# A change to a kernel

A Trainium2 kernel in Tile. Each change is traced through the code before it is run; then its result is given, and at the end why.

## The inputs

From the reference program:

~~~python
D_MODEL = 1024
BATCH = 1
SEQ = 256
DEPTH = 1
RET_WIDTH = D_MODEL
RET_HEADS = 8
RET_HEAD_DIM = RET_WIDTH // RET_HEADS
RET_CHUNK = 128
ROPE_BASE = 10000.0
LRU_WIDTH = D_MODEL
LRU_BLOCKS = 8
LRU_BLOCK_DIM = LRU_WIDTH // LRU_BLOCKS
LRU_C = 8.0
CONV_WIDTH = 4
MIX_WIDTH = RET_WIDTH + LRU_WIDTH
IN_SPLITS = (RET_WIDTH, 2 * RET_WIDTH, 3 * RET_WIDTH, 4 * RET_WIDTH, 4 * RET_WIDTH + LRU_WIDTH)
IN_WIDTH = 4 * RET_WIDTH + 2 * LRU_WIDTH
NORM_EPS = 1e-6
D_MIX = D_MODEL
HEAD_DIM = 64
ATTN_WIDTH = D_MIX // 2
CONV_WIDTH_2 = D_MIX // 4
POOL_WIDTH = D_MIX - ATTN_WIDTH - CONV_WIDTH_2
N_ATTN_HEADS = ATTN_WIDTH // HEAD_DIM
POOL_WINDOWS = (2, 4, 8, 16)
N_POOL_GROUPS = len(POOL_WINDOWS)
POOL_GROUP = POOL_WIDTH // N_POOL_GROUPS
CONV_K = 3
MOBA_BLOCK = 256
MOBA_TOP_K = 3
NUM_BUCKETS = 32
MAX_DISTANCE = 1024
D_FF = ((8 * D_MODEL // 3 + 255) // 256) * 256
IN_COLS = 3 * ATTN_WIDTH + 3 * CONV_WIDTH_2 + POOL_WIDTH
DEEPNORM_ALPHA = (2.0 * DEPTH) ** 0.25
def setup_inputs(seed=0):
    out = dict(first_inputs(seed))
    for name, value in second_inputs(seed + 1).items():
        if name != "x":
            out[name + "_2"] = value
    for name, value in third_inputs(seed + 2).items():
        if name != "x":
            out[name + "_3"] = value
    return out
def setup_inputs(seed=0):
    import zlib
    import numpy as np
    out = dict(_drawn_inputs(seed))
    spreads = {}
    factors = {'conv_b': 3.721,
     'gate_a_b': 8.0,
     'gate_x_b': 8.0,
     'mem_norm_3': 8.0,
     'ffn1_norm_3': 5.315,
     'xattn_norm_3': 8.0,
     'ffn2_norm_3': 5.523,
     'rwkv_w1_3': 8.0,
     'rwkv_w2_3': 8.0,
     'rwkv_a0_3': 6.872,
     'rwkv_k_k_3': 8.0,
     'rwkv_k_a_3': 5.341,
     'rwkv_ln_w_3': 6.423,
     'rwkv_ln_b_3': 8.0,
     'gmlp_v_norm_3': 33.467,
     'gmlp_b_s_3': 5.336}
    for name, (base, spread) in spreads.items():
        noise = np.random.default_rng([zlib.crc32(name.encode()), seed]).standard_normal(out[name].shape)
        drawn = base * np.exp(spread * noise) if base else spread * noise
        out[name] = __import__('jax').numpy.asarray(drawn.astype(out[name].dtype))
    for name, factor in factors.items():
        out[name] = (out[name] * factor).astype(out[name].dtype)
    return out
~~~

## The kernel

This version passes the check below. Parts that the changes do not touch are left out, as marked.

~~~python
import math
from contextlib import ExitStack
import numpy as np
import concourse.bass as bass
import concourse.tile as tile
from concourse import mybir
from concourse._compat import with_exitstack
F32 = mybir.dt.float32
R32 = mybir.dt.float32r
F16 = mybir.dt.float16
I32 = mybir.dt.int32
AF = mybir.ActivationFunctionType
ALU = mybir.AluOpType
AX = mybir.AxisListType
P = 128
T = 256
# ... lines 17 to 62 left out
def _rope():
    inv = 10000.0 ** (-np.arange(0, P, 2, dtype=np.float64) / P)
    ang = np.arange(T, dtype=np.float64)[None, :] * inv[:, None]
# ... lines 66 to 86 left out
def _pool_counts():
    pos = np.arange(1, T + 1, dtype=np.float32)
    rows = [np.repeat((np.float32(1) / np.minimum(pos, np.float32(w)))[None], 64, 0) for w in (2, 4, 8, 16)]
    a = np.concatenate(rows).reshape(2, P, T).transpose(1, 0, 2)
# ... lines 91 to 113 left out
def blocks_of(i):
    w = {}
    a = i["w_in"]
    for n, key in enumerate(("in_q", "in_k", "in_v", "in_gr", "in_x", "in_gl")):
        part = a[:, n * D:(n + 1) * D]
        w[key] = _groups(part) if key == "in_v" else _tiles(part)
# ... lines 120 to 162 left out
def arrays_of(i):
# ... lines 164 to 166 left out
    out["vecs"] = np.ascontiguousarray(np.concatenate([_vec(i[n]) for n, _ in VECS], 1))
# ... lines 168 to 186 left out
class Block:
# ... lines 188 to 195 left out
    def both(self, s):
        h, o = divmod(s.start, WB // 2)
        return self.parts[h][:, :, o:o + s.stop - s.start]
class Pair:
# ... lines 200 to 206 left out
    def hi(self, k, n=None, i=0):
        k, o = divmod(k, 4)
        return self.parts[k][:, o if n is None else slice(o, o + n), i]
# ... lines 210 to 213 left out
class Net:
# ... lines 215 to 236 left out
        self.pre, self.post, self.raws, self.wait = [], [], 2, False
        self.sent, self.clock, self.queue, self.idle = {0: 0.0}, 0.0, 0.0, 1.0
    def nm(self, s):
        self.n += 1
        return f"{s}_{self.n}"
# ... lines 242 to 258 left out
    def psum(self, tag="d", bufs=4, cols=512):
        return self.pp.tile([P, cols], F32, tag=tag, name=self.nm("ps" + tag), bufs=bufs)
# ... lines 261 to 288 left out
        self.later(1, f, post=True)
    def chain(self, *fs):
        for i, f in enumerate(fs):
            self.later(i + 1, f)
    def later(self, n, f, post=False):
        (self.post if post else self.pre).append([n, f])
# ... lines 295 to 309 left out
    def _dma(self, chunks=1):
        key, j = self.plan[self.dma_i]
        t = self.slot([P, WB])
        n = WB // chunks
        for c in range(chunks):
            self.nc.sync.dma_start(t[:, c * n:(c + 1) * n], self.io["w_" + key][j][:, c * n:(c + 1) * n])
# ... lines 316 to 321 left out
    def _split(self):
# ... lines 323 to 327 left out
        s = slice(part * WB // 2, (part + 1) * WB // 2)
# ... lines 329 to 367 left out
    def take(self, key, hold=False, both=True):
        i = self.take_i
        assert self.plan[i][0] == key, (self.plan[i], key)
        if not hold:
            self.done()
        self._need(i, int(both))
# ... lines 374 to 395 left out
    def mul(self, out, w, x, k, first, last, wide=False):
        mm = self.nc.tensor.matmul
        self.clock += 0.43 if len(w) == 1 else 0.3 if wide else 0.32
        self.idle = 0.0
        if len(w) == 1:
            mm(out[:, :T], w[0], x[:, k], start=first, stop=last)
            return
        if wide:
            mm(out, w[0], x.two(k), start=first, stop=False)
        else:
            mm(out[:, :T], w[0], x.hi(k), start=first, stop=False)
            mm(out[:, :T], w[0], x.lo(k), start=False, stop=False)
        mm(out[:, :T], w[1], x.hi(k), start=False, stop=last)
    def mul_tok(self, out, x, k, t, block, s, first, last):
        mm = self.nc.tensor.matmul
# ... lines 411 to 413 left out
        ts = slice(t * P, (t + 1) * P)
        if block.whole is not None:
            mm(out, x[:, k, ts], block[s][0], start=first, stop=last)
            return
        hi, lo = x.hi(k)[:, ts], x.lo(k)[:, ts]
        if wide:
            w = block[s]
            mm(out, hi, w[0], start=first, stop=False)
            mm(out, hi, w[1], start=False, stop=False)
            mm(out, lo, w[0], start=False, stop=last)
        else:
            mm(out, hi, block.both(s), start=first, stop=False)
            mm(out[:, :T], lo, block[s][0], start=False, stop=last)
    def linear(self, key, x, kt, mt, evict, drain=True, late=None, extra=None, before=None, spare=2, wide=False):
        n0 = {8: 4, 16: 2}.get(kt, 0) if late is None else late
        extra = extra or (1 if kt > 8 else 4)
        if n0:
            blocks = [self.take(key, hold=b > 0) for b in range(n0 * kt // 16)]
            ps = [self.psum("xd"[m >= spare]) for m in range(n0)]
            for k in range(kt):
                if before:
                    before(k)
                for m in range(n0):
                    b, j = divmod(m * kt + k, 16)
                    s = slice(j * P, (j + 1) * P)
# ... lines 439 to 447 left out
        for m in range(n0, mt):
            ps = self.psum()
            for k in range(kt):
                j = m * kt + k
                if j % 16 == 0:
                    block = self.take(key, both=False)
                elif j % 16 == 8:
                    self.second()
                s = slice((j % 16) * P, (j % 16 + 1) * P)
# ... lines 457 to 466 left out
            if m < mt - 1:
                for _ in range(n):
# ... lines 469 to 474 left out
            if m == mt - 1:
                for _ in range(n):
# ... lines 477 to 482 left out
    def linear_tok(self, key, x, ng, evict, drain=True, every=2, late=False, extra=False):
        held = []
        for g in range(ng):
            ps = [self.psum() for _ in range(2)]
            for k in range(KD):
                if k % 4 == 0:
                    block = self.take(key, both=False)
                elif k % 4 == 2:
                    self.second()
                s = slice(k % 4 * 512, (k % 4 + 1) * 512)
# ... lines 493 to 522 left out
    def rms_start(self, gname, g0=0, halves=True, final=False, want="rows"):
# ... lines 524 to 549 left out
    def rms_stats(self, st, at=2, short=False):
        if st["want"] != "rows":
# ... lines 552 to 561 left out
            if at:
                self.later(at, cols)
# ... lines 564 to 567 left out
            at += 2
# ... lines 569 to 584 left out
        if at:
            self.later(at, run)
# ... lines 587 to 591 left out
        ps = self.psum("x")
# ... lines 593 to 596 left out
    def setup(self):
# ... lines 598 to 600 left out
        ps = self.psum("x")
        for _ in range(self.WARM):
# ... lines 603 to 607 left out
        key, j = self.plan[0]
        self.raw[0] = self.slot([P, WB])
        tiles = lambda a: a.rearrange("p (m k c) -> p m k c", m=2, k=KD)
        for a, b in self.STEPS:
            nc.sync.dma_start(xf[:, a * T:b * T], io["x0"][:, a * T:b * T])
            nc.sync.dma_start(tiles(self.raw[0])[:, :, a:b], tiles(io["w_" + key][j])[:, :, a:b])
# ... lines 614 to 622 left out
        for _ in range(2):
            self._dma()
        self.ident, self.mean = misc[:, :P], misc[:, P:]
        self.one = self.const([P, 1], tag="one")
        nc.gpsimd.memset(self.one, 1.0)
        self.act(self.one, self.one)
    def block1(self):
# ... lines 630 to 660 left out
        self.hl[0].parts = [self.slot([P, 2, WB // 2], R32) for _ in range(2)]
        for a, b in self.STEPS:
            for k in range(a, b):
                self.split(x[:, k], xp.hi(k), xp.lo(k), self.col("norm_in_g", k))
            for m, t in enumerate(self.hl[0].parts):
                s = slice(a * P, b * P)
# ... lines 667 to 698 left out
        def ev_x(m, ps):
# ... lines 700 to 702 left out
            for j, ps in held:
                nc.vector.tensor_mul(xr[:, j], ps[:, :T], r)
                at = 2 if m > 4 else 1 + j // 2
                self.later(at, lambda j=j: last(j))
                self.later(at + 1, lambda j=j: taps(j))
                self.later(at + 2, lambda j=j: gate(j))
# ... lines 709 to 746 left out
        for n, at in enumerate((7, 9, 11, 14, 16, 19, 21, 23)):
            self.later(at, lambda n=n: scan(n))
# ... lines 749 to 788 left out
        def attend(h, pt):
# ... lines 790 to 794 left out
            at = lambda t: room[1][:, t, h * P:(h + 1) * P]
            def copy():
                for t in range(2):
                    self.act(at(t), po[:, t * P:(t + 1) * P], accum_out=mu[:, 2 * h + t:2 * h + t + 1])
                self.ts(mu[:, 2 * h:2 * h + 2], mu[:, 2 * h:2 * h + 2], -1.0 / P)
            def squares():
                for t in range(2):
                    i = 2 * h + t
                    self.act(self.tmp("t")[:, :P], at(t), AF.Square, bias=mu[:, i:i + 1], accum_out=gv[:, i:i + 1])
# ... lines 804 to 826 left out
        def gate_out(k, ps, other):
# ... lines 828 to 830 left out
            def silu():
                o[0] = other()
                self.act(g, g, AF.Silu)
            def out():
                nc.vector.tensor_mul(g, o[0], g)
                self.split(g, yp.hi(k), yp.lo(k), lazy=True)
# ... lines 837 to 861 left out
    def ln_finish(self, st, gname, bname, nxt=None, units=(2, 2, 2)):
# ... lines 863 to 867 left out
        ps = self.psum("x")
# ... lines 869 to 881 left out
        ps = self.psum("x")
# ... lines 883 to 909 left out
        self.rms_stats(nxt, at=3)
    def mem_start(self):
# ... lines 912 to 916 left out
        def end():
            self.drop(m)
            r = self.rms_stats(st, at=0)
# ... lines 920 to 925 left out
        self.later(8, end, post=True)
        self.mem_dram = self.pd.tile([2, P, WB], F32, name="mem_dram", tag="mem_dram")
        self.fill_n = 0
    def fill(self, n=1):
        out = []
        x = self.mem["xp"]
        for u in range(self.fill_n, self.fill_n + n):
# ... lines 933 to 939 left out
            if u < 8:
                for k in range(KD):
                    s = slice((u % 2 * 8 + k) * P, (u % 2 * 8 + k + 1) * P)
                    self.mul(ps, self.mem_w[s], x, k, k == 0, k == KD - 1, wide=True)
                out.append(lambda u=u, ps=ps: self.merge(self.mem_k[:, u], ps))
            else:
                g, t = divmod(u - 8, 2)
                for k in range(KD):
                    self.mul_tok(ps, x, k, t, self.mem_w, slice(k * 256, (k + 1) * 256), k == 0, k == KD - 1)
# ... lines 949 to 966 left out
    def mem_load(self):
        self.mem_k, self.mem_v = self.slot([P, KD, T]), self.slot([P, 2, D])
        for i, t in enumerate((self.mem_k, self.mem_v)):
# ... lines 970 to 975 left out
        row = self.tmp("e", 512, bufs=4)[:8, :384]
# ... lines 977 to 983 left out
    def block2(self, st):
# ... lines 985 to 1004 left out
        v, at = vat[:, :2], vat[:, 2:]
# ... lines 1006 to 1009 left out
        S = self.tmp("asum", [P, 8, 2], bufs=1)
        mx = self.tmp("amax", [P, 8, 2], bufs=1)
        def soft(h):
            s = slice(64 * (h % 2), 64 * (h % 2) + 64)
# ... lines 1014 to 1017 left out
            parts = ((0, slice(0, P)), (1, slice(P, 384)))
# ... lines 1019 to 1035 left out
        def attend(h, e):
# ... lines 1037 to 1041 left out
            def out():
                for t in range(2):
                    self.act(at[:, t, h * 64:(h + 1) * 64], po[:, t * 64:(t + 1) * 64], scale=S[:, h, t:t + 1])
# ... lines 1045 to 1047 left out
        def turned(m):
            pt = self.psum("x")
            for t in range(2):
                nc.tensor.transpose(pt[:, t * P:(t + 1) * P], at[:, t, m * P:(m + 1) * P], self.ident)
# ... lines 1052 to 1158 left out
    def swiglu(self, st, f, l, nxt):
# ... lines 1160 to 1163 left out
        rows = {}
        def ev(g, t, ps):
            s = rows[g, t] = self.tmp("t")
# ... lines 1167 to 1176 left out
        def turn(g):
# ... lines 1178 to 1182 left out
            for i in range(2):
                for t in range(2):
                    nc.tensor.transpose(pt[:, i * T + t * P:i * T + (t + 1) * P], rows[g, t][:, i * P:(i + 1) * P],
                                        self.ident)
            both = pt.rearrange("p (i t) -> p i t", i=2)
            hi, lo = hp.hi(m, 2), hp.lo(m, 2)
            rest = lambda: nc.vector.tensor_sub(lo, both, hi.bitcast(F32))
            if g < KF // 2 - 1:
                self.soon(lambda: nc.scalar.copy(hi, both))
                self.later(1, rest)
            else:
                nc.scalar.copy(hi, both)
# ... lines 1195 to 1205 left out
    def xattn(self, st, l, nxt):
# ... lines 1207 to 1210 left out
        S = self.tmp("xs", [P, 4, 2], bufs=1)
# ... lines 1212 to 1215 left out
        def soft(h):
# ... lines 1217 to 1227 left out
            def expo():
                for t in range(2):
                    s = slice(t * T, (t + 1) * T)
                    self.act(e[:, s], ps[:, s], AF.Exp, scale=rc16[:, t:t + 1], bias=mx[:, h, t:t + 1],
                             accum_out=S[:, h, t:t + 1])
            def scale():
                nc.vector.reciprocal(S[:, h], S[:, h])
                for t in range(2):
                    s = slice(t * T, (t + 1) * T)
# ... lines 1237 to 1274 left out
    def gmlp(self, st, nxt):
# ... lines 1276 to 1281 left out
        v = [self.slot([P, 2 * D]) for _ in range(2)]
# ... lines 1283 to 1303 left out
        def mix(m, u):
            pv = self.psum("x")
            for c in range(2):
                nc.tensor.matmul(pv[:, c * P:(c + 1) * P], v[c][:, m * P:(m + 1) * P], ws[:, m], start=True, stop=True)
            t = self.tmp("t")
            def out():
                self.stt(t.rearrange("p (c t) -> p c t", c=2), pv[:, :T].rearrange("p (c t) -> p c t", c=2),
                         self.col("gmlp_v_norm_3", m), bs[:, m:m + 1].to_broadcast([P, 2, P]), ALU.mult, ALU.add)
                nc.vector.tensor_mul(t, t, u)
                self.split(t, yp.hi(m), yp.lo(m), lazy=True)
# ... lines 1314 to 1329 left out
    def rwkv(self, st, nxt):
        nc, io, x, r = self.nc, self.io, self.x, st["r"]
        mm, mul, add = nc.tensor.matmul, ALU.mult, ALU.add
# ... lines 1333 to 1344 left out
        wl = [self.slot([P, WB]) for _ in range(3)]
        for t, n in zip(wl, ("lora1", "lora2", "lora3")):
            nc.sync.dma_start(t[:, :io[n].shape[1]], io[n])
        h, dx = self.slot([P, KD, T]), self.slot([P, KD, T])
        parts = lambda key: self.slot([P, KD, T]) if key in self.WHOLE else Pair(self, KD)
# ... lines 1350 to 1373 left out
        def inputs(k):
# ... lines 1375 to 1382 left out
            ts[k] = [self.tmp("t") for _ in range(3)]
            for u, i in zip(ts[k], (1, 4, 5)):
# ... lines 1385 to 1387 left out
        self.keep, self.wait = 2, True
# ... lines 1389 to 1398 left out
        def room():
            BK.extend(self.slot([P, 4, 2, 4, 64]) for _ in range(2))
# ... lines 1401 to 1406 left out
        psl, sums = [], []
# ... lines 1408 to 1410 left out
        def lora(k):
            if k == 0:
                psl.extend(self.psum("x") for _ in range(2))
            for n, (t, w, c) in enumerate(zip(ts.pop(k), (c1[:, k, :64], c1[:, k, 64:], g1[:, k]), (0, 64, P))):
                for s in range(2):
                    mm(psl[s][:, c:c + w.shape[1]], t[:, s * P:(s + 1) * P], w, start=k == n == 0, stop=k == 7,
                       skip_group_check=True)
# ... lines 1418 to 1430 left out
        def turn():
            pt = [self.psum("x") for _ in range(2)]
            for n, (c, w) in enumerate(((0, P), (P, P), (T, 32))):
# ... lines 1434 to 1441 left out
        def total(i, m, t, sl):
            if i == m == 0:
                sums.append(self.psum("x"))
            for s in range(2):
                c = i * 32 + s * 16 + 2 * m
                mm(sums[0][:, c:c + 2], t[:, s * P:(s + 1) * P], sl, start=True, stop=True)
        sqs = []
        def ev_k(m, ps):
            if m % 2 == 0:
                sqs.append(self.tmp("e", 512, bufs=4))
            sq = sqs[-1][:, m % 2 * T:m % 2 * T + T]
            nc.scalar.copy(outer(BK, m), q4(ps[:, :T]))
            self.act(inner(BK, m), q4(ps[:, :T]), scale=self.col("rwkv_k_k_3", m))
            self.act(sq, ps[:, :T], AF.Square, scale=self.col("rwkv_k_k_3", m))
            self.later(1, lambda: total(0, m, sq, sel))
        def norms(f):
            nv, n_, na = (nn[:, i, :, 8 * f:8 * f + 8] for i in range(3))
            self.ts(nv, sums[0][:, :32].rearrange("p (s h) -> p s h", s=2)[:, :, 8 * f:8 * f + 8], 1e-24, None, ALU.max)
            self.rsqrt(n_, nv, na)
            self.later(1, lambda: turn_norms(f))
        def turn_norms(f):
            ps = self.psum("x")
            for s in range(2):
                nc.tensor.transpose(ps[:8, s * P:(s + 1) * P], nn[:, 1, s, 8 * f:8 * f + 8], self.ident)
            self.soon(lambda: nc.scalar.copy(nt[:8, f], ps[:8, :T]))
        self.later(5, lambda: norms(0), post=True)
        self.later(9, lambda: norms(1), post=True)
        def lora2(m):
            ps, pa = self.psum("x"), self.psum("x")
            s = slice(1024 + m * P, 1024 + (m + 1) * P)
            mm(ps[:, :T], wl[0][:64, s], tw[:64, 0], start=True, stop=True)
            mm(pa[:, :T], wl[0][64:, s], tw[64:, 0], start=True, stop=True)
            ring = late[0]
            L, ta, ka = self.tmp("t"), ring[:, m % 3], ring[:, 3 + m % 5]
            kr, beta = outer(BK, m), inner(BK, m)
            ip = pe = None
            p4 = lambda i: pe[:, :, i:i + 64].rearrange("p (c e) s -> p c e s", e=2)
            def acts():
                self.act(L, ps[:, :T], AF.Tanh, scale=0.5, bias=w0h[:, m:m + 1])
                self.act(ta, pa[:, :T], AF.Tanh, scale=0.5, bias=a0h[:, m:m + 1])
                self.act(ka, ta, scale=kah[:, m:m + 1], bias=kb[:, m:m + 1])
                self.act(L, L, bias=self.one)
            def scan():
                nc.vector.tensor_tensor_scan(L, reset, L, 0.0, op0=mul, op1=add)
                nc.vector.tensor_mul(q4(ka), kr, q4(ka))
            def exps():
                nonlocal ip, pe
                ip, pe = self.tmp("t"), self.tmp("e", 512, bufs=4)[:, :260].rearrange("p (c s) -> p c s", c=4)
                nb = self.psum("x")
                mm(nb[:, :T], heads[:, m % 4], nt[:, m // 4], start=True, stop=True)
                self.soon(lambda: nc.vector.tensor_mul(beta, beta, q4(nb[:, :T])))
                nc.gpsimd.memset(pe[:, :, 0:1], 1.0)
                self.act(ip, L, AF.Exp, scale=NDEC / 2)
                self.act(pe[:, :, 1:], L.rearrange("p (c s) -> p c s", c=4), AF.Exp, scale=-NDEC / 2)
            def inverses():
                nc.vector.tensor_mul(kr, q4(ka), q4(ip))
                self.stt(ip, ta, 1.0, ip, add, mul)
            def scaled():
                nc.vector.tensor_mul(inner(AR, m), beta, p4(0))
                self.stt(beta, q4(ip), 0.5, beta, mul, mul)
                nc.gpsimd.tensor_copy(pend[:, m], pe[:, :, 64])
            def with_r():
                rho = outer(AR, m)
                nc.vector.tensor_mul(q4(ka), rho, q4(ka))
                nc.vector.tensor_mul(rho, rho, p4(1))
                self.later(1, lambda: total(1, m, ka, selr[:, m]))
                if m < 6:
                    self.later(1, lambda: self.mid.append(lambda: gram(m)))
                else:
                    self.later(1, lambda: gram(m))
            self.soon(acts)
            self.chain(scan, exps, inverses, scaled)
            late_r[m] = with_r
        def gates(m):
            ps = self.psum("x")
            for i in range(2):
                s, o = slice((m + i) * P, (m + i + 1) * P), ps[:, i * T:(i + 1) * T]
                mm(o, wl[1][:, s], tw[:, 1], start=True, stop=False)
                mm(o, wl[1][:, 1024 + (m + i) * P:1024 + (m + i + 1) * P], tw[:, 2], start=False, stop=True)
            nc.scalar.copy(flat(g[:, m:m + 2]), ps)
        G, BT = [], []
        Gh = lambda hd: G[hd // 4][:, hd % 4]
        def gram(m):
            if m % 2 == 0:
# ... lines 1526 to 1536 stand in the diff
            if m % 2:
                send(m // 2)
            if m == 7:
                fetch()
        def by_tokens(m):
            if m % 4 == 0:
                BT.append(self.slot([P, 4, 4, P]))
            bk = BK[m // 4][:, m % 4].rearrange("p c (e q) s -> p (c e) (q s)", e=2)
            t = self.tmp("e", 512, bufs=4)
            nc.vector.tensor_mul(t.rearrange("p (c s) -> p c s", c=4), bk, pend[:, m, :, None].to_broadcast([P, 4, P]))
            def turn():
                pt = self.psum("x")
                for c in range(4):
                    nc.tensor.transpose(pt[:, c * P:(c + 1) * P], t[:, c * P:(c + 1) * P], self.ident)
                nc.scalar.copy(flat(BT[m // 4][:, m % 4]), pt)
                if m % 4 == 3:
                    self.drop(BK[m // 4])
            self.later(1, turn)
        blk = [slice(32 * i, 32 * i + 32) for i in range(4)]
        copies = [nc.scalar.copy, nc.vector.tensor_copy]
        dram = [self.pd.tile([P, 32, 32], F32, name=n, tag=n) for n in ("low_dram", "inv_dram")]
        sq = lambda a: a.rearrange("p (s t) -> p s t", s=32)
        def send(i):
            gq = G[i].rearrange("p h (c e) t -> p h c e t", e=2)
            for n, s in enumerate(blk):
                o = 32 * n + 8 * i
                nc.sync.dma_start(dram[0][o:o + 8].rearrange("q s t -> s q t"), gq[s, :, :, 1 - n // 2, s])
        def fetch():
            uy.append(self.slot([P, WB]))
            nc.sync.dma_start(sq(uy[0][:, :1024]), dram[0])
            y = uy[0][:, 1024:]
            nc.gpsimd.memset(y, 0.0)
            nc.gpsimd.memset(y[:, ::33], 1.0)
        def column(s):
            u, y = sq(uy[0][:, :1024]), sq(uy[0][:, 1024:])
            j, t = s + 1, 31 - s
            w = self.tmp("t")[:, :j * t].rearrange("p (j t) -> p j t", j=j)
            nc.vector.tensor_mul(w, u[:, s:j, j:].to_broadcast([P, j, t]), y[:, :j, s:j].to_broadcast([P, j, t]))
            nc.vector.tensor_sub(y[:, :j, j:], y[:, :j, j:], w)
        def gather():
            inv.append(self.slot([P, 32, 64]))
            nc.gpsimd.memset(flat(inv[0]), 0.0)
            nc.sync.dma_start(dram[1], sq(uy[0][:, 1024:]))
            for n in (0, 2, 1, 3):
                s = blk[n]
                nc.sync.dma_start(inv[0][s, :, blk[n % 2]], dram[1][s].rearrange("q j t -> j q t"))
        uy, inv = [], []
        def beside(i):
            X = sq(uy[0][:, :1024])
            ps = {}
            at = lambda p: slice(p * 32, (p + 1) * 32)
            def across():
                ps[0] = self.psum("x")
                for p in range(8):
                    hd, cp = divmod(8 * i + p, 2)
                    for n, c in ((0, 2 * cp + 1), (2, 2 * cp)):
                        mm(ps[0][blk[n + 1], at(p)], Gh(hd)[blk[n], c, blk[n + 1]], X[blk[n], 8 * i + p],
                           start=True, stop=True)
                for n in (0, 2):
                    copies[n // 2](flat(X[blk[n + 1], 8 * i:8 * i + 8]), ps[0][blk[n + 1], :T])
            def corner():
                ps[0] = self.psum("x")
                for p in range(8):
                    for n in (0, 2):
                        mm(ps[0][blk[n], at(p)], X[blk[n + 1], 8 * i + p], inv[0][blk[n + 1], 8 * i + p, blk[1]],
                           start=True, stop=True)
                for n in (0, 2):
                    self.ts(inv[0][blk[n], 8 * i:8 * i + 8, blk[1]], ps[0][blk[n], :T].rearrange("p (a c) -> p a c", c=32), -1.0)
            return across, corner
        def zipped(steps, n):
            def run():
                for f in steps[:n]:
                    f()
                del steps[:n]
                if steps:
                    self.later(1, run)
            self.later(1, run)
        AR, late, late_r = [], [], {}
        def room_r():
            xr.append(parts("rw_r"))
            late.append(self.slot([P, KD, T]))
            self.keep = 1
        self.later(5, room_r)
        for k in range(KD):
            self.later(5 + k // 3, lambda k=k: mixed(0, k, xr[0]))
        for m in range(8):
            self.later(m + 5, lambda m=m: lora2(m))
        self.linear("rw_k", xk, KD, 8, ev_k, drain=False, late=4, before=before)
        self.done()
        self.drop(xk)
        AR.extend(self.slot([P, 4, 2, 4, 64]) for _ in range(2))
        xv = dx if "rw_v" in self.WHOLE else parts("rw_v")
        for k in range(KD):
            self.later(1 + k // 2, lambda k=k: mixed(3, k, xv))
        def mixes_end():
            self.drop(h, *[] if xv is dx else [dx])
            self.keep = 3
        self.later(4, mixes_end)
        self.later(5, lambda: self.drop(wl[0]))
        self.keep, self.raws = 1, 1
        def ev_r(m, ps):
            nc.scalar.copy(outer(AR, m), q4(ps[:, :T]))
            self.soon(late_r[m])
        self.linear("rw_r", xr[0], KD, 8, ev_r, drain=False, late=0)
# ... lines 1641 to 1649 stand in the diff
        def ev_v(gr, t, ps):
            for e in range(2):
                s = slice(64 * e, 64 * e + 64)
                nc.scalar.copy(SV[t][s, e, gr * 512:(gr + 1) * 512], ps[s])
        self.keep, self.raws, self.limit = 0, 2, self.take_i + 4
        self.linear_tok("rw_v", xv, 2, ev_v, drain=False, every=1)
        self.done()
        self.drop(xv)
        nc.vector.tensor_copy(nn[:, 3], sums[0][:, 32:64].rearrange("p (s h) -> p s h", s=2))
        bonus = nn[:, 3]
        self.drain()
        self.drop(cst)
        work = self.slot([P, WB])
        Rs = work[:, :1024].rearrange("p (f m i) -> p f m i", f=2, m=8)
        ST = work[:, 1024:1536].rearrange("p (m i) -> p m i", m=8)
        SD = work[:, 1536:].rearrange("p (m i) -> p m i", m=8)
        yt = self.slot([P, 2, D])
        bst = self.tmp("bst2", [P, 16, 6], bufs=1)
        bag = self.tmp("bag2", [P, 32, 2], bufs=1)
        gn = self.tmp("gn", [P, 3, 32], bufs=1)
        m4 = lambda a: a.rearrange("p (m i) -> p m i", m=4)
        rows = [(slice(64 * e, 64 * e + 64), slice(64 - 64 * e, P - 64 * e)) for e in (0, 1, 0, 1)]
        svf = lambda c: SV[c // 2][:, c % 2].rearrange("p (m f i) -> p m f i", m=8, f=2)
# ... lines 1673 to 1730 stand in the diff
            s = slice(16 * t, 16 * t + 16)
            def stats(i):
                for hd in range(4 * i, 4 * i + 4):
                    nc.vector.bn_stats(bst[:, hd], y[:, hd])
                for hd in range(4 * i, 4 * i + 4):
                    nc.vector.bn_aggr(bag[:, t * 16 + hd], bst[:, hd])
            def factor():
                self.ts(gn[:, 0, s], bag[:, s, 1], 64e-5, None, add)
                self.rsqrt(gn[:, 1, s], gn[:, 0, s], gn[:, 2, s])
            def apply(q):
                hs, s = slice(8 * q, 8 * q + 8), slice(t * 16 + 8 * q, t * 16 + 8 * q + 8)
                nc.vector.tensor_sub(y[:, hs], y[:, hs], bag[:, s, 0:1].to_broadcast([P, 8, 64]))
                nc.vector.tensor_mul(y[:, hs], y[:, hs], gn[:, 1, s, None].to_broadcast([P, 8, 64]))
            return [lambda i=i: stats(i) for i in range(4)] + [factor] + [lambda q=q: apply(q) for q in range(2)]
        def bonuses(q, t):
            for e in range(2):
                p, hs = slice(64 * e, 64 * e + 64), slice(8 * q, 8 * q + 8)
                sv = SV[t][p, e].rearrange("p (h i) -> p h i", h=16)[:, hs]
                nc.vector.tensor_mul(bv[p, t].rearrange("p (h i) -> p h i", h=16)[:, hs], sv,
                                     bonus[p, t, hs, None].to_broadcast([64, 8, 64]))
        def gated(m, t):
            pt, o = self.psum("x"), slice(t * P, (t + 1) * P)
            for n, src in enumerate((yt, bv)):
                nc.tensor.transpose(pt[:, n * P:(n + 1) * P], src[:, t, m * P:(m + 1) * P], self.ident)
            def out():
                self.act(yo[:, m, o], pt[:, :P], scale=self.col("rwkv_ln_w_3", m), bias=self.col("rwkv_ln_b_3", m))
# ... lines 1757 to 1765 stand in the diff
        self.drop(*wl[1:])
        for i in range(0, 32, 8):
            for n in (0, 2):
                nc.vector.transpose(uy[0][blk[n], 32 * i:32 * i + 256], inv[0][blk[n], i:i + 8, blk[0]])
        steps = [beside(i) for i in range(4)]
        for n in range(2):
            for st in steps:
                st[n]()
        self.drop(*uy)
        bv, yo = self.slot([P, 2, D]), self.slot([P, KD, T])
        self.limit = None
        for q in range(2):
# ... lines 1778 to 1789 stand in the diff
                        self.tock()
                        self.pump()
        blocks = []
        steps = normal(1)
        def half(m, t):
            ps, o = self.psum(), slice(t * P, (t + 1) * P)
            for k in range(KD):
                j = m % 2 * KD + k
                mm(ps[:, :P], blocks[m // 2][j * P:(j + 1) * P][0], yo[:, k, o], start=k == 0, stop=k == KD - 1)
            def evict():
                nc.vector.tensor_add(x[:, m, o], ps[:, :P], x[:, m, o])
                if t:
                    self.rms_feed(nx, m, x[:, m])
            self.later(1 + 2 * (1 - t), evict)
        nx = None
        for m in range(8):
            self.tick()
            if m % 2 == 0:
                blocks.append(self.take("rw_o", hold=True))
            half(m, 0)
            self.pump()
            for f in steps[m:m + 1 + (m == 5)] if m < 6 else []:
                f()
            if m in (5, 6):
                for i in range(4):
                    gated(4 * (m - 5) + i, 1)
                    self.tock()
            if m == 6:
                self.drop(work, *inv, *SV, *G, *BT, *AR)
                nx = nxt()
        for m in range(8):
            self.tick()
            half(m, 1)
            self.tock()
            if m % 2:
                self.drop(*self.cur.pop(0).parts)
            self.pump()
        self.drain()
        self.drop(yt, bv, g, yo)
        self.mem_load()
        self.rms_stats(nx)
        return nx
    def final(self, st):
        self.drain()
        for k, n in ((0, 1), (1, 1), (2, 2), (4, 2), (6, 2)):
            xg = st["xg"][:, k:k + n]
            self.nc.vector.tensor_mul(xg, xg, st["r"][:, None].to_broadcast([P, n, T]))
            self.nc.sync.dma_start(self.io["out"][:, k * T:(k + n) * T], xg.rearrange("p k t -> p (k t)"))
    def store(self):
        self.nc.sync.dma_start(self.io["out"], self.x.rearrange("p k t -> p (k t)"))
def program(tc, io, plan, dev=None):
    with ExitStack() as ctx:
        net = Net(ctx, tc, io, plan)
        ctx.enter_context(tc.manual_schedule())
        net.setup()
        def begin(*a, **kw):
            st = net.rms_start(*a, **kw)
            for k in range(KD):
                net.rms_feed(st, k, net.x[:, k], lazy=False)
            net.rms_stats(st)
            return st
        start = lambda *a, **kw: lambda: net.rms_start(*a, **kw)
        if dev == "b1":
            st = net.block1()
            net.drain()
            for k in range(KD):
                net.stt(net.x[:, k], net.x[:, k], net.col("norm_out_g", k), st["r"], ALU.mult, ALU.mult)
            net.store()
        elif dev == "b12":
            net.block2(net.block1())
            net.store()
        elif dev == "ffn":
            st = net.swiglu(begin("ffn1_norm_3"), "ffn1", 0, start("mix_norm_3", halves=False))
            net.store()
        elif dev == "rwkv":
            net.mem_start()
            net.drain()
            for _ in range(12):
                net.fill()[0]()
            net.mem_keys_end()
# ... lines 1870 to 1872 left out
        elif dev == "xat":
            net.mem_start()
            net.drain()
            for _ in range(16):
# ... lines 1877 to 1886 left out
        else:
            st = net.block2(net.block1())
            for l in range(2):
                st = net.swiglu(st, "ffn1", l, start("mix_norm_3", 8 * l, halves=l == 1, want="both" if l else "rows"))
# ... lines 1891 to 1908 left out
~~~

## The check

Each version is built for the chip and then run in the instruction-level simulator with its race detector on. The run must end, and the outputs must be finite and agree with the reference within bounds. A version can fail by a data race, a semaphore race, a deadlock, NaN or inf, wrong values, a read of memory that it has not written, or a refusal by the build. The simulator fills memory that was never written with NaN and refuses most reads of bytes that still belong to an earlier tile. Tile gives a tile its slot at its first write; tiles of one tag take their slots in the order in which the code first writes them, while other ready work may be reordered; a deadlock over slots is found when the kernel is built.

## Change 1, to the kernel above

~~~diff
--- before.py
+++ after.py
@@ -1526,11 +1526,12 @@
                 G.append(self.slot([P, 4, 4, P]))
                 self.keep = max(self.keep - 1, 0)
             ar, bk = (b[m // 4][:, m % 4].rearrange("p c (e q) s -> p (c e) (q s)", e=2) for b in (AR, BK))
-            for hd in range(2):
-                ps = self.psum("xd"[m < 5])
-                s = slice(64 * hd, 64 * hd + 64)
-                for c in range(4):
+            ps2 = [self.psum("xd"[m < 5]) for _ in range(2)]
+            for c in range(4):
+                for hd, ps in enumerate(ps2):
+                    s = slice(64 * hd, 64 * hd + 64)
                     mm(ps[:, c * P:(c + 1) * P], bk[s, c], ar[s, c], start=True, stop=True)
+            for hd, ps in enumerate(ps2):
                 nc.vector.tensor_mul(Gh(2 * m + hd).rearrange("p (a e) c -> p a e c", e=2),
                                      ps.rearrange("p (a e c) -> p a e c", a=2, e=2),
                                      gmask[:, None].to_broadcast([P, 2, 2, P]))
@@ -1641,9 +1642,6 @@
         self.drop(*xr)
         SV = [self.slot([P, 2, D]) for _ in range(2)]
         self.later(2, lambda: self.drop(*late))
-        for t in range(2):
-            for e in range(2):
-                nc.gpsimd.memset(SV[t][64 - 64 * e:P - 64 * e, e], 0.0)
         for m in range(8):
             self.later(2 + m // 4, lambda m=m: by_tokens(m))
         self.later(3, lambda: zipped([lambda s=s: column(s) for s in range(31)] + [gather], 4))
@@ -1673,58 +1671,56 @@
         key = [slice(64 * f, 64 * f + 64) for f in range(2)]
         def chain(q):
             ms, mq = range(4 * q, 4 * q + 4), slice(4 * q, 4 * q + 4)
-            R, Y = [None, None], [None, None]
-            at = lambda m: slice((m - 4 * q) * 64, (m - 4 * q + 1) * 64)
-            def state(out, c, k, first):
-                for m in ms:
-                    for f in range(2):
-                        mm(out[f][:, at(m)], AR[q][key[f], m % 4, c // 2, k], ST[key[f], m], start=first and m == ms[0],
-                           stop=True, skip_group_check=True)
+            R = lambda c, f: m4(banks[f][rows[c][1], q * T:(q + 1) * T])
+            Y = lambda c, f: m4(banks[2 + f][rows[c][0], q * T:(q + 1) * T])
+            pairs = [(m, f) for m in ms for f in range(2)]
+            first = lambda m: m == 0
+            def state(out, c, k, fresh):
+                for m, f in pairs:
+                    mm(out(c, f)[:, m - ms[0]], AR[q][key[f], m % 4, c // 2, k], ST[key[f], m],
+                       start=fresh and first(m), stop=True, skip_group_check=True)
             def direct(c):
-                a0 = 64 - 64 * (c % 2)
-                for f in range(2):
-                    ps = self.psum("d")
-                    R[f], Y[f] = ps[:, :T], ps[:, T:]
-                    for m in ms:
-                        mm(R[f][rows[c][1], at(m)], Gh(2 * m + f)[:, c, a0:a0 + 64], svf(c)[:, m, f],
-                           start=m == ms[0], stop=c == 0, skip_group_check=True)
+                pv, a0 = rows[c][0], 64 - 64 * (c % 2)
+                return [lambda m=m, f=f: mm(R(c, f)[:, m - ms[0]], Gh(2 * m + f)[pv, c, a0:a0 + 64], svf(c)[pv, m, f],
+                                            start=first(m), stop=c == 0, skip_group_check=True) for m, f in pairs]
             def right(c):
                 pb = rows[c][1]
                 if c:
-                    state([t[pb] for t in R], c, 2 * (c % 2) + 1 - c % 2, False)
+                    state(R, c, 2 * (c % 2) + 1 - c % 2, False)
                 for f in range(2):
-                    copies[f](Rs[pb, f, mq], m4(R[f][pb]))
+                    copies[f](Rs[pb, f, mq], R(c, f))
             def solve(c):
                 e = c % 2
                 pv, pb = rows[c]
                 ps = self.psum("x")
-                for f in range(2):
-                    for m in ms:
-                        o = f * T + (m - 4 * q) * 64
-                        mm(ps[pb, o:o + 64], inv[0][pb, 4 * m + 2 * f + c // 2], Rs[pb, f, m], start=True, stop=True)
+                other = direct(c + 2) if c < 2 else []
+                for i, (m, f) in enumerate(pairs):
+                    o = f * T + (m - ms[0]) * 64
+                    mm(ps[pb, o:o + 64], inv[0][pb, 4 * m + 2 * f + c // 2], Rs[pb, f, m], start=True, stop=True)
+                    for g in other[i:i + 1]:
+                        g()
                 self.act(svf(c)[pb, mq, 0], m4(ps[pb, :T]), scale=-1.0)
                 self.ts(svf(c)[pb, mq, 1], m4(ps[pb, T:]), -1.0)
                 if c:
-                    state([t[pv] for t in Y], c, 2 * e + e, True)
+                    state(Y, c, 2 * e + e, True)
             def step(c):
                 if c < 3:
                     ps = self.psum("x")
-                    for m in ms:
-                        for f in range(2):
-                            mm(ps[key[f], at(m)], BT[q][:, m % 4, c, key[f]], svf(c)[:, m, f], start=True, stop=True)
+                    for m, f in pairs:
+                        o = (m - ms[0]) * 64
+                        mm(ps[key[f], o:o + 64], BT[q][:, m % 4, c, key[f]], svf(c)[:, m, f], start=True, stop=True)
                     if c:
                         nc.vector.tensor_mul(SD[:, mq], ST[:, mq], pend[:, mq, c:c + 1].to_broadcast([P, 4, 64]))
                         nc.vector.tensor_add(ST[:, mq], SD[:, mq], m4(ps[:, :T]))
                     else:
                         nc.vector.tensor_copy(ST[:, mq], m4(ps[:, :T]))
                 r0 = 64 * (c % 2)
-                for f in range(2):
-                    for m in ms:
-                        mm(Y[f][rows[c][0], at(m)], Gh(2 * m + f)[:, c, r0:r0 + 64], svf(c)[:, m, f],
-                           start=c == 0 and m == ms[0], stop=True, skip_group_check=True)
+                for m, f in pairs:
+                    mm(Y(c, f)[:, m - ms[0]], Gh(2 * m + f)[:, c, r0:r0 + 64], svf(c)[:, m, f],
+                       start=c == 0 and first(m), stop=True, skip_group_check=True)
                 y4 = yt[:, c // 2].rearrange("p (m f i) -> p m f i", m=8, f=2)
                 for f in range(2):
-                    copies[f](y4[rows[c][0], mq, f], m4(Y[f][rows[c][0]]))
+                    copies[f](y4[rows[c][0], mq, f], Y(c, f))
             return direct, right, solve, step
         def normal(t):
             y = yt[:, t].rearrange("p (h i) -> p h i", h=16)
@@ -1757,9 +1753,12 @@
                 nc.vector.tensor_add(yo[:, m, o], yo[:, m, o], pt[:, P:T])
                 nc.vector.tensor_mul(yo[:, m, o], yo[:, m, o], g[:, m, o])
             self.soon(out)
+        banks = [self.psum("d") for _ in range(4)]
         chains = [chain(q) for q in range(2)]
         for direct, _, _, _ in chains:
-            direct(0)
+            for both in zip(direct(0), direct(1)):
+                for f in both:
+                    f()
         g = self.slot([P, KD, T])
         for m in range(0, 8, 2):
             gates(m)
@@ -1778,12 +1777,12 @@
             for t in range(2):
                 self.later(2 + 4 * q + 2 * t, lambda q=q, t=t: bonuses(q, t))
         for i, f in enumerate(normal(0)):
-            self.later(15 + i, f)
+            self.later(13 + i // 2, f)
         for m in range(8):
-            self.later(22 + m, lambda m=m: gated(m, 0))
+            self.later(17 + m, lambda m=m: gated(m, 0))
         for c in range(4):
             for f in range(4):
-                if f or c:
+                if f:
                     for ch in chains:
                         self.tick()
                         ch[f](c)
~~~

### Trace

1. The hunks, in order.
- `gram`: two PSUM tiles `ps2` of tag "x" or "d" live together; matmuls alternate `hd`; multiplies follow.
- The four `gpsimd.memset` on `SV[t]` are removed.
- `chain`: `R` and `Y` become views of four fixed `banks`, columns `q * T:(q + 1) * T`; `first` is `m == 0`; `direct` returns closures contracting over `pv` only; `solve` interleaves `direct(c + 2)`.
- `banks` takes four "d" tiles; `direct(0)` and `direct(1)` are issued zipped.
- Delays of `normal(0)` and `gated` shrink; `if f:` drops `direct` from the loop.

2. `gram`. `hd = 0` reads partitions 0-63 and `hd = 1` reads 64-127, so these are two row tiles. Does one bank receive both? No: `ps2[0]` and `ps2[1]` are separate live tiles. Every matmul has `start=True, stop=True` on its own 128 columns, so cleared bits cost nothing.

3. Removed memsets. They zeroed `SV[t][64:128, 0]` and `SV[t][0:64, 1]`. `ev_v` writes `SV[t][s, e]` with `s = 64e:64e+64`. So `svf(c)` holds values on `pv = rows[c][0]`, and its `pb` half is now unwritten until `solve(c)`.
- `direct` reads `svf(c)[pv, m, f]`, written by `ev_v`.
- `solve(c)` writes `svf(c)[pb, mq, 0]` and `[pb, mq, 1]`, the whole `pb` half for that chain's four `m`.
- `step(c)` reads `svf(c)[:, m, f]` on 128 partitions, after `solve(c)` of the same chain.
- `bonuses` reads `SV[t][p, e]` with `p = 64e:64e+64`, the `ev_v` half.
Each read has a writer ahead of it. The zero half contributed nothing to the old `direct`, so the 64-row contraction gives the same product. Tile derives waits from access history.

4. Geometry. For c = 0, 2: `pv = 0:64`, `pb = 64:128`, `a0 = 64`. For c = 1, 3: `pv = 64:128`, `pb = 0:64`, `a0 = 0`. `R(0, f)` and `R(2, f)` share `banks[f]` partitions 64-127; `R(1, f)` and `R(3, f)` share partitions 0-63. Chain 0 has columns 0-255 with m = 0..3, chain 1 has columns 256-511 with m = 4..7. `first(m)` is true only in chain 0. The Trainium skill, PSUM — Partial Sum Buffer, states that a first matmul clears the written-bits of the whole 2 KiB bank on the quadrants it writes, and that a later matmul without the flag overwrites where the bit is clear and adds where it is set.

5. Opening `direct(0)` and `direct(1)`. Chain 0, m = 0, f = 0: c = 0 clears `banks[0]` quadrants 2-3; c = 1 clears quadrants 0-1. f = 1 does the same for `banks[1]`. m = 1..3 and then all of chain 1 overwrite on clear bits. The values are right on every column.

6. Row tiles in step 5. `direct(0)` reads rows 0-63 and writes `banks[f]` partitions 64-127. The next matmul, `direct(1)`, reads rows 64-127 and writes the same bank, partitions 0-63. Is that a bank conflict? The same PSUM page quotes the vendor that different row tiles may not access one bank at once, while its measured error is for one bank and quadrant, and different quadrants of one bank ran clean for pairs of engines. These pairs write quadrants 2-3 against 0-1. Whether the race detector works per bank or per quadrant here, the Trainium skill does not say. `across` and `corner` alternate rows `blk[0]`/`blk[2]` into disjoint quadrants of one bank, the same shape, but that alone closes nothing. This stays a possible fault.

7. Loop order, code order with `if f:`: for each c, `right` q0, `right` q1, `solve` q0, `solve` q1, `step` q0, `step` q1.
- c = 0: `right(0)` copies both chains' `R(0, f)` out. `solve(0)` q0 issues `direct(2)`; its m = 0 clears quadrants 2-3 of both banks, for both chains. Chain 1's `R(0)` needs no more accumulation and was copied already. `solve(0)` q1 overwrites columns 256-511 on clear bits.
- c = 1: `right(1)` adds `state(R, 1, ..., False)` on partitions 0-63. Those bits were set by `direct(1)` and untouched by `direct(2)`, which wrote quadrants 2-3. Both chains add, then copy. `solve(1)` q0 issues `direct(3)` and clears quadrants 0-1 after both adds.
- c = 2, 3: `right` adds onto `direct(2)` and `direct(3)` with bits set; `other` is empty.
`other` has 8 entries and `pairs` 8, so all are issued. The program runs under `tc.manual_schedule()`, and matmuls complete in program order per the Trainium skill, TensorE: Matmul & The Clock Gate.

8. `Y`. c = 0: no `state`; `step(0)` q0 m = 0 clears `banks[2 + f]` quadrants 0-1, the rest overwrite, and q1 overwrites. c = 1: `solve(1)` q0 `state(Y, ..., True)` clears quadrants 2-3 at m = 0; q1 overwrites on clear bits; `step(1)` adds for both chains. c = 2: the clear of quadrants 0-1 comes after `step(0)` copied `Y(0)`. c = 3 mirrors c = 1. No chain's open sum is cleared: the only start precedes the other chain's first write.

9. Neighbours in `solve`. At c = 0 the solve matmul reads rows 64-127 into an "x" tile; `direct(2)` reads rows 0-63 into `banks[f]`. These are different banks. In `state`, `key[f]` row tiles go to different banks by f. At c = 1, the last `direct(3)` (rows 64-127, `banks[1]`) is followed by `state(Y)` into `banks[2]`. `direct(1)` data in `banks[0]` came from rows 64-127 and `state(R, 1)` f = 0 adds from rows 0-63, far later and behind a wait on `ST`. The copies go to ScalarE for f = 0 and VectorE for f = 1, each on its own bank.

10. Slots. "d" has `bufs=4` and `banks` takes all four: two at `direct`, two at `step(0)` and onward. Does any other "d" tile need a slot meanwhile? `gates`, `beside`, `gated`, `solve` and `step` use "x". The `psum` call of `fill` is in lines left out. `half` takes "d" only after the loop, when the last `R` and `Y` copies have freed the banks.

11. Delays. The loop now has 3 × 2 = 6 ticks per c, if `later` counts `tick` (lines left out). `yt[:, 0]` is complete after `step(1)` q1, tick 12. `normal(0)` starts at 13; before, 14 ticks and start 15, the same margin of one. Seven steps fall on 13, 13, 14, 14, 15, 15, 16, in list order. `gated(m, 0)` runs at 17..24, after both `apply` steps and after `bonuses` at 2 and 6. The loop has 24 ticks, so `yo[:, 7, 0:128]` is queued at the last one; `out` goes through `soon`. Before, 22 + 7 = 29 stood against 30 ticks, so the margin narrows from one to zero, with the `tock` of tick 24 still ahead of `half(0, 0)`.

12. Weighing. No fault is certain. The possible ones, by order met: a "d" slot demand, found when the kernel is built, then the row-tile pairs of step 6 sharing `banks[f]`, then a late `yo` write at tick 24. The riskiest new access is the zipped `direct(0)`/`direct(1)` write, kept on disjoint quadrants by `R = lambda c, f: m4(banks[f][rows[c][1], q * T:(q + 1) * T])`. The version is expected to pass.

Verdict before the run: it passes the check (chance of passing: 66 in 100).

### Result

The version passed the check.

## Why change 1 passed

A near version failed with a data race:

~~~text
PsumBankConflict: PSUM bank conflict (core 0): PE WRITE(psd_1129_8673) and the earlier PE WRITE(psd_1129_8673) both use PSUM bank 7, partitions 0-31, and nothing orders them: the earlier instruction is PE instruction #5376 and engine PE is only synchronized with PE instructions through #5351. PSUM collision: two Tensor Engine matmuls from different row tiles (stationary operands at SBUF partitions 0 and 64, tiling mode 64x64) write the same PSUM bank quadrant (partitions 0-63 and 0-63) without ordering. The PE array runs different row tiles of one tiling mode concurrently; on trn2 this is NRT error 1004 (PSUM_COLLISION) at 4 or more fp32 columns per matmul and silently wrong sums at 1-2 colu [cut]
~~~

From that version to this one (the hunks that bear on the fault; one other is left out):

~~~diff
--- before.py
+++ after.py
@@ -1672,23 +1672,22 @@
         def chain(q):
             ms, mq = range(4 * q, 4 * q + 4), slice(4 * q, 4 * q + 4)
-            banks = [self.psum("d") for _ in range(2)]
-            R = lambda c: banks[c % 2][rows[c][1]].rearrange("p (f m i) -> p f m i", f=2, m=4)
-            Y = lambda c: banks[c % 2][rows[c][0]].rearrange("p (f m i) -> p f m i", f=2, m=4)
+            R = lambda c, f: m4(banks[f][rows[c][1], q * T:(q + 1) * T])
+            Y = lambda c, f: m4(banks[2 + f][rows[c][0], q * T:(q + 1) * T])
             pairs = [(m, f) for m in ms for f in range(2)]
-            first = lambda m, f: (m, f) == (ms[0], 0)
+            first = lambda m: m == 0
             def state(out, c, k, fresh):
                 for m, f in pairs:
-                    mm(out[:, f, m - ms[0]], AR[q][key[f], m % 4, c // 2, k], ST[key[f], m],
-                       start=fresh and first(m, f), stop=True, skip_group_check=True)
+                    mm(out(c, f)[:, m - ms[0]], AR[q][key[f], m % 4, c // 2, k], ST[key[f], m],
+                       start=fresh and first(m), stop=True, skip_group_check=True)
             def direct(c):
                 pv, a0 = rows[c][0], 64 - 64 * (c % 2)
-                return [lambda m=m, f=f: mm(R(c)[:, f, m - ms[0]], Gh(2 * m + f)[pv, c, a0:a0 + 64], svf(c)[pv, m, f],
-                                            start=first(m, f), stop=c == 0, skip_group_check=True) for m, f in pairs]
+                return [lambda m=m, f=f: mm(R(c, f)[:, m - ms[0]], Gh(2 * m + f)[pv, c, a0:a0 + 64], svf(c)[pv, m, f],
+                                            start=first(m), stop=c == 0, skip_group_check=True) for m, f in pairs]
             def right(c):
                 pb = rows[c][1]
                 if c:
-                    state(R(c), c, 2 * (c % 2) + 1 - c % 2, False)
+                    state(R, c, 2 * (c % 2) + 1 - c % 2, False)
                 for f in range(2):
-                    copies[f](Rs[pb, f, mq], R(c)[:, f])
+                    copies[f](Rs[pb, f, mq], R(c, f))
             def solve(c):
                 e = c % 2
@@ -1704,5 +1703,5 @@
                 self.ts(svf(c)[pb, mq, 1], m4(ps[pb, T:]), -1.0)
                 if c:
-                    state(Y(c), c, 2 * e + e, True)
+                    state(Y, c, 2 * e + e, True)
             def step(c):
                 if c < 3:
@@ -1755,4 +1754,5 @@
                 nc.vector.tensor_mul(yo[:, m, o], yo[:, m, o], g[:, m, o])
             self.soon(out)
+        banks = [self.psum("d") for _ in range(4)]
         chains = [chain(q) for q in range(2)]
         for direct, _, _, _ in chains:
~~~

The weakest place is `state`, whose loop `for m, f in pairs` alternates stationary operands `AR[q][key[f], ...]` at partitions 0 and 64, so neighbouring matmuls come from different row tiles.

In the near version the output was `out[:, f, m - ms[0]]` inside `banks[c % 2][rows[c][1]]`, so both values of `f` wrote one bank on the same 64 partitions. The message matches this: stationary operands at partitions 0 and 64, outputs "0-63 and 0-63". As printed, cut at its end, it gives no source line. The pair is likely `state(R(c), ...)` at c = 1, the first `state` call, where `rows[1][1]` is 0:64.

The passing lines `R = ... banks[f][...]` and `Y = ... banks[2 + f][...]` give each row tile of `state` its own bank, as the per-`f` `self.psum("d")` did before the change.

The message states the rule per bank and quadrant. That let the zipped `direct(0)`/`direct(1)` through: they share `banks[f]` but write partitions 64-127 against 0-63.

The Trainium skill, PSUM — Partial Sum Buffer, measures the error per bank and quadrant, but its vendor quote forbids different row tiles in one bank at the same time, whatever the quadrant. The message and that quote disagree, and the zipped pair on a chip is not run.

With both chains sharing banks, `first = lambda m: m == 0` keeps chain 1 from clearing chain 0's written-bits.

The trace in hindsight. Step 9 decided it with "`key[f]` row tiles go to different banks by f"; steps 7 and 8 closed the written-bits.

The counts of step 11 hold: the old loop had 6 + 3 × 8 = 30 ticks, the new one has 24, and the margin goes from one to zero.

Step 6 is false in one detail, that `corner` alternates rows `blk[0]`/`blk[2]`. Only `across` does; the stationary operand of `corner` is `X[blk[n + 1], 8 * i + p]`, at `blk[1]` and `blk[3]`, and its outputs are at `blk[0]` and `blk[2]`. The shape it was cited for, two row tiles in disjoint quadrants of one bank, still holds.

The result settles step 6 for the checker only, which works per quadrant. Steps 10 and 11 rested on left-out `fill` and `tick`; the pass shows no slot deadlock and no late `yo`.

To carry over. When a change repacks matmul outputs into shared PSUM tiles, list each pair of one tiling mode, neighbouring or not, whose operands start at different partitions, such as 0 and 64, and check that the two land in different banks, or at least in different quadrants, or that a wait or an explicit drain orders them. Then check that only the first matmul issued per bank and quadrant carries `start` while another sum there is open.
